# dt projection with channels on partitions, and the router's column sums folded before their matmul

A Trainium2 kernel in raw Bass, reviewed for correctness before it was run.

## The reference

~~~python
import math
import jax, jax.numpy as jnp
from jax import lax
import numpy as np
D_MODEL = 1024
BATCH = 1
SEQ = 512
DEPTH = 1
SSD_HEADDIM = 64
SSD_HEADS = 24
SSD_INNER = SSD_HEADS * SSD_HEADDIM
SSD_GROUPS = 4
SSD_STATE = 128
SSD_CONV = 5
SSD_CHUNK = 128
SSD_BC = 2 * SSD_GROUPS * SSD_STATE
XBC_DIM = SSD_INNER + SSD_BC
S5_GROUP = 16
S5_WIDTH = 768
S5_GROUPS = S5_WIDTH // S5_GROUP
S5_STATE = 64
N_BRANCHES = 2
IN_COLS = SSD_INNER + XBC_DIM + 2 * SSD_HEADS + S5_WIDTH + N_BRANCHES * D_MODEL
SPLITS = (SSD_INNER, SSD_INNER + XBC_DIM, SSD_INNER + XBC_DIM + 2 * SSD_HEADS,
          SSD_INNER + XBC_DIM + 2 * SSD_HEADS + S5_WIDTH)
N_EXPERTS = 16
EXPERT_FF = 2816
CAPACITY_FACTOR = 2
DEEPNORM_ALPHA = (2.0 * DEPTH) ** 0.25
DEEPNORM_BETA = (8.0 * DEPTH) ** -0.25
LN_EPS = 1e-5
RMS_EPS = 1e-5
F32 = jnp.float32
kernel_name = "hybrid_ssd_s5_ec_moe_deepnorm"
def _layer_norm(x, g, b):
    xf = x.astype(F32)
    mu = jnp.mean(xf, -1, keepdims=True)
    var = jnp.mean(jnp.square(xf - mu), -1, keepdims=True)
    return ((xf - mu) * lax.rsqrt(var + LN_EPS) * g.astype(F32) + b.astype(F32)).astype(x.dtype)
def _dwconv_centred(x, w, b):
    k = w.shape[0]
    y = lax.conv_general_dilated(x, w[:, None, :].astype(x.dtype), window_strides=(1,),
                                 padding=[(k // 2, k // 2)],
                                 dimension_numbers=('NWC', 'WIO', 'NWC'),
                                 feature_group_count=x.shape[-1])
    return y + b.astype(x.dtype)
def _ssd_scan(xh, dt, a, bm, cm):
    bsz, l, h, p = xh.shape
    g, n = bm.shape[-2:]
    hg = h // g
    q = SSD_CHUNK
    c = l // q
    xdt = (xh.astype(F32) * dt[..., None]).reshape(bsz, c, q, g, hg, p)
    bc = bm.astype(F32).reshape(bsz, c, q, g, n)
    cc = cm.astype(F32).reshape(bsz, c, q, g, n)
    cs = jnp.cumsum((dt * a).reshape(bsz, c, q, g, hg), axis=2)
    seg = cs[:, :, :, None] - cs[:, :, None, :]
    mask = jnp.tril(jnp.ones((q, q), bool))[None, None, :, :, None, None]
    decay = jnp.where(mask, jnp.exp(jnp.where(mask, seg, 0.0)), 0.0)
    cb = jnp.einsum('bcqgn,bcsgn->bcqsg', cc, bc)
    wts = cb[..., None] * decay
    y_diag = jnp.einsum('bcqsgh,bcsghp->bcqghp', wts, xdt)
    last = cs[:, :, -1:]
    xw = xdt * jnp.exp(last - cs)[..., None]
    states = jnp.einsum('bcsgn,bcsghp->bcghpn', bc, xw)
    chunk_decay = jnp.exp(last[:, :, 0])
    def step(carry, inp):
        st, dec = inp
        return carry * dec[..., None, None] + st, carry
    init = jnp.zeros((bsz, g, hg, p, n), F32)
    _, prev = lax.scan(step, init, (jnp.moveaxis(states, 1, 0), jnp.moveaxis(chunk_decay, 1, 0)))
    prev = jnp.moveaxis(prev, 0, 1)
    y_off = jnp.einsum('bcqgn,bcghpn->bcqghp', cc, prev) * jnp.exp(cs)[..., None]
    return (y_diag + y_off).reshape(bsz, l, h, p)
def _ssd_branch(z, xbc, dt_raw, conv_w, conv_b, a_log_f, a_log_b, dt_bias_f, dt_bias_b,
                d_skip, norm_g, w_out):
    bsz, l, _ = z.shape
    xbc = jax.nn.silu(_dwconv_centred(xbc, conv_w, conv_b))
    xs, bm, cm = jnp.split(xbc, [SSD_INNER, SSD_INNER + SSD_BC // 2], axis=-1)
    xh = xs.reshape(bsz, l, SSD_HEADS, SSD_HEADDIM)
    bm = bm.reshape(bsz, l, SSD_GROUPS, SSD_STATE)
    cm = cm.reshape(bsz, l, SSD_GROUPS, SSD_STATE)
    dt_f_raw, dt_b_raw = jnp.split(dt_raw.astype(F32), 2, axis=-1)
    dt_f = jax.nn.softplus(dt_f_raw + dt_bias_f.astype(F32))
    dt_b = jax.nn.softplus(dt_b_raw + dt_bias_b.astype(F32))
    a_f = -jnp.exp(a_log_f.astype(F32))
    a_b = -jnp.exp(a_log_b.astype(F32))
    flip = lambda t: jnp.flip(t, axis=1)
    y_f = _ssd_scan(xh, dt_f, a_f, bm, cm)
    y_b = flip(_ssd_scan(flip(xh), flip(dt_b), a_b, flip(bm), flip(cm)))
    y = y_f + y_b + xh.astype(F32) * d_skip.astype(F32)[:, None]
    y = y.reshape(bsz, l, SSD_INNER) * jax.nn.silu(z.astype(F32))
    y = y.reshape(bsz, l, SSD_GROUPS, SSD_INNER // SSD_GROUPS)
    y = y * lax.rsqrt(jnp.mean(y * y, -1, keepdims=True) + RMS_EPS)
    y = y.reshape(bsz, l, SSD_INNER) * norm_g.astype(F32)
    return y.astype(z.dtype) @ w_out
def _s5_direction(ug, a_re, a_im, log_step, b_re, b_im):
    lam = lax.complex(a_re.astype(F32), a_im.astype(F32))
    step = jnp.exp(log_step.astype(F32))[:, None]
    a_bar = jnp.exp(lam * step)
    b_bar = ((a_bar - 1.0) / lam)[..., None] * lax.complex(b_re.astype(F32), b_im.astype(F32))
    bu = jnp.einsum('blgk,gpk->blgp', ug.astype(F32).astype(jnp.complex64), b_bar)
    a_seq = jnp.broadcast_to(a_bar, (1, ug.shape[1]) + a_bar.shape)
    def combine(e1, e2):
        a1, b1 = e1
        a2, b2 = e2
        return a2 * a1, a2 * b1 + b2
    _, states = lax.associative_scan(combine, (a_seq, bu), axis=1)
    return states
def _s5_branch(u, a_re_f, a_im_f, log_step_f, a_re_b, a_im_b, log_step_b,
               b_re, b_im, c_re, c_im, d_skip, w_glu_a, w_glu_b):
    bsz, l, _ = u.shape
    ug = u.reshape(bsz, l, S5_GROUPS, S5_GROUP)
    s_f = _s5_direction(ug, a_re_f, a_im_f, log_step_f, b_re, b_im)
    s_b = jnp.flip(_s5_direction(jnp.flip(ug, 1), a_re_b, a_im_b, log_step_b, b_re, b_im), 1)
    c = lax.complex(c_re.astype(F32), c_im.astype(F32))
    y = jnp.real(jnp.einsum('blgp,gkp->blgk', s_f + s_b, c)).reshape(bsz, l, S5_WIDTH)
    y = y + u.astype(F32) * d_skip.astype(F32)
    y = jax.nn.gelu(y).astype(u.dtype)
    return (y @ w_glu_a) * jax.nn.sigmoid(y @ w_glu_b)
def _expert_choice_ffn(x, w_router, w_e1, w_e3, w_e2):
    bsz, n, d = x.shape
    cap = CAPACITY_FACTOR * n // N_EXPERTS
    aff = jax.nn.softmax((x @ w_router).astype(F32), axis=-1)
    gate, idx = lax.top_k(jnp.swapaxes(aff, 1, 2), cap)
    xin = jax.vmap(lambda xb, ib: xb[ib])(x, idx)
    hid = jax.nn.silu(jnp.einsum('becd,edf->becf', xin, w_e1)) * jnp.einsum('becd,edf->becf', xin, w_e3)
    y = jnp.einsum('becf,efd->becd', hid, w_e2) * gate[..., None].astype(x.dtype)
    flat_idx = (idx + (jnp.arange(bsz, dtype=idx.dtype) * n)[:, None, None]).reshape(-1)
    out = jax.ops.segment_sum(y.reshape(-1, d), flat_idx, num_segments=bsz * n)
    return out.reshape(bsz, n, d)
def _layer(h, w_in, conv_w, conv_b, ssd_a_log_f, ssd_a_log_b, ssd_dt_bias_f, ssd_dt_bias_b,
           ssd_d, ssd_norm_g, w_out_ssd, s5_a_re_f, s5_a_im_f, s5_log_step_f, s5_a_re_b,
           s5_a_im_b, s5_log_step_b, s5_b_re, s5_b_im, s5_c_re, s5_c_im, s5_d, w_glu_a, w_glu_b,
           w_o, ln1_g, ln1_b, w_router, w_e1, w_e3, w_e2, ln2_g, ln2_b):
    proj = h @ w_in
    z, xbc, dt_raw, u, gates = jnp.split(proj, SPLITS, axis=-1)
    y_a = _ssd_branch(z, xbc, dt_raw, conv_w, conv_b, ssd_a_log_f, ssd_a_log_b,
                      ssd_dt_bias_f, ssd_dt_bias_b, ssd_d, ssd_norm_g, w_out_ssd)
    y_b = _s5_branch(u, s5_a_re_f, s5_a_im_f, s5_log_step_f, s5_a_re_b, s5_a_im_b, s5_log_step_b,
                     s5_b_re, s5_b_im, s5_c_re, s5_c_im, s5_d, w_glu_a, w_glu_b)
    g_a, g_b = jnp.split(gates, 2, axis=-1)
    mix = jax.nn.sigmoid(g_a) * y_a + jax.nn.sigmoid(g_b) * y_b
    h = _layer_norm(DEEPNORM_ALPHA * h + mix @ w_o, ln1_g, ln1_b)
    h = _layer_norm(DEEPNORM_ALPHA * h + _expert_choice_ffn(h, w_router, w_e1, w_e3, w_e2), ln2_g, ln2_b)
    return h
def setup_inputs(seed: int = 0) -> dict:
    key = jax.random.key(seed)
    ks = iter(jax.random.split(key, 48))
    L_ = DEPTH
    def nrm(shape, scale):
        return jax.random.normal(next(ks), (L_,) + shape, F32) * scale
    def unif(shape, lo, hi):
        return jax.random.uniform(next(ks), (L_,) + shape, F32, lo, hi)
    def dt_bias():
        dt = jnp.exp(unif((SSD_HEADS,), math.log(1e-3), math.log(1e-1)))
        return dt + jnp.log(-jnp.expm1(-dt))
    a_im_base = jnp.pi * jnp.arange(S5_STATE, dtype=F32)
    inp = {}
    inp["x"] = jax.random.normal(next(ks), (BATCH, SEQ, D_MODEL), F32)
    inp["w_in"] = nrm((D_MODEL, IN_COLS), D_MODEL ** -0.5)
    inp["conv_w"] = nrm((SSD_CONV, XBC_DIM), SSD_CONV ** -0.5)
    inp["conv_b"] = nrm((XBC_DIM,), 0.01)
    inp["ssd_a_log_f"] = jnp.log(unif((SSD_HEADS,), 1.0, 16.0))
    inp["ssd_a_log_b"] = jnp.log(unif((SSD_HEADS,), 1.0, 16.0))
    inp["ssd_dt_bias_f"] = dt_bias()
    inp["ssd_dt_bias_b"] = dt_bias()
    inp["ssd_d"] = 1.0 + nrm((SSD_HEADS,), 0.1)
    inp["ssd_norm_g"] = 1.0 + nrm((SSD_INNER,), 0.02)
    inp["w_out_ssd"] = nrm((SSD_INNER, D_MODEL), SSD_INNER ** -0.5)
    inp["s5_a_re_f"] = -0.5 + nrm((S5_GROUPS, S5_STATE), 0.01)
    inp["s5_a_im_f"] = a_im_base + nrm((S5_GROUPS, S5_STATE), 0.01)
    inp["s5_log_step_f"] = unif((S5_GROUPS,), math.log(1e-3), math.log(1e-1))
    inp["s5_a_re_b"] = -0.5 + nrm((S5_GROUPS, S5_STATE), 0.01)
    inp["s5_a_im_b"] = a_im_base + nrm((S5_GROUPS, S5_STATE), 0.01)
    inp["s5_log_step_b"] = unif((S5_GROUPS,), math.log(1e-3), math.log(1e-1))
    inp["s5_b_re"] = nrm((S5_GROUPS, S5_STATE, S5_GROUP), (2 * S5_GROUP) ** -0.5)
    inp["s5_b_im"] = nrm((S5_GROUPS, S5_STATE, S5_GROUP), (2 * S5_GROUP) ** -0.5)
    inp["s5_c_re"] = nrm((S5_GROUPS, S5_GROUP, S5_STATE), S5_STATE ** -0.5)
    inp["s5_c_im"] = nrm((S5_GROUPS, S5_GROUP, S5_STATE), S5_STATE ** -0.5)
    inp["s5_d"] = nrm((S5_WIDTH,), 1.0)
    inp["w_glu_a"] = nrm((S5_WIDTH, D_MODEL), S5_WIDTH ** -0.5)
    inp["w_glu_b"] = nrm((S5_WIDTH, D_MODEL), S5_WIDTH ** -0.5)
    inp["w_o"] = nrm((D_MODEL, D_MODEL), DEEPNORM_BETA * D_MODEL ** -0.5)
    inp["ln1_g"] = 1.0 + nrm((D_MODEL,), 0.02)
    inp["ln1_b"] = nrm((D_MODEL,), 0.02)
    inp["w_router"] = nrm((D_MODEL, N_EXPERTS), D_MODEL ** -0.5)
    inp["w_e1"] = nrm((N_EXPERTS, D_MODEL, EXPERT_FF), D_MODEL ** -0.5)
    inp["w_e3"] = nrm((N_EXPERTS, D_MODEL, EXPERT_FF), D_MODEL ** -0.5)
    inp["w_e2"] = nrm((N_EXPERTS, EXPERT_FF, D_MODEL), DEEPNORM_BETA * EXPERT_FF ** -0.5)
    inp["ln2_g"] = 1.0 + nrm((D_MODEL,), 0.02)
    inp["ln2_b"] = nrm((D_MODEL,), 0.02)
    return inp
def reference(x, w_in, conv_w, conv_b, ssd_a_log_f, ssd_a_log_b, ssd_dt_bias_f, ssd_dt_bias_b,
              ssd_d, ssd_norm_g, w_out_ssd, s5_a_re_f, s5_a_im_f, s5_log_step_f, s5_a_re_b,
              s5_a_im_b, s5_log_step_b, s5_b_re, s5_b_im, s5_c_re, s5_c_im, s5_d, w_glu_a, w_glu_b,
              w_o, ln1_g, ln1_b, w_router, w_e1, w_e3, w_e2, ln2_g, ln2_b):
    h = x
    for i in range(DEPTH):
        h = _layer(h, w_in[i], conv_w[i], conv_b[i], ssd_a_log_f[i], ssd_a_log_b[i],
                   ssd_dt_bias_f[i], ssd_dt_bias_b[i], ssd_d[i], ssd_norm_g[i], w_out_ssd[i],
                   s5_a_re_f[i], s5_a_im_f[i], s5_log_step_f[i], s5_a_re_b[i], s5_a_im_b[i],
                   s5_log_step_b[i], s5_b_re[i], s5_b_im[i], s5_c_re[i], s5_c_im[i], s5_d[i],
                   w_glu_a[i], w_glu_b[i], w_o[i], ln1_g[i], ln1_b[i], w_router[i], w_e1[i],
                   w_e3[i], w_e2[i], ln2_g[i], ln2_b[i])
    return h
_drawn_inputs = setup_inputs
def setup_inputs(seed=0):
    import zlib
    import numpy as np
    out = dict(_drawn_inputs(seed))
    spreads = {}
    factors = {'conv_b': 8.0,
     'ssd_d': 3.826,
     'ssd_norm_g': 21.216,
     's5_a_re_f': 64.0,
     's5_a_im_f': 49.064,
     's5_log_step_f': 46.264,
     's5_a_re_b': 64.0,
     's5_a_im_b': 47.632,
     's5_log_step_b': 46.096,
     's5_b_re': 46.56,
     's5_b_im': 46.424,
     's5_c_re': 47.352,
     's5_c_im': 46.072,
     'ln1_b': 2.742,
     'ln2_g': 24.356,
     'ln2_b': 23.056,
     'w_glu_b': 18.232,
     's5_d': 2.925,
     'w_glu_a': 2.694}
    for name, (base, spread) in spreads.items():
        noise = np.random.default_rng([zlib.crc32(name.encode()), seed]).standard_normal(out[name].shape)
        drawn = base * np.exp(spread * noise) if base else spread * noise
        out[name] = __import__('jax').numpy.asarray(drawn.astype(out[name].dtype))
    for name, factor in factors.items():
        out[name] = (out[name] * factor).astype(out[name].dtype)
    return out
~~~

## The kernel before

This version passed the check below.

Parts that the change does not touch are left out, as marked.

~~~python
from contextlib import ExitStack
import numpy as np
import concourse.bass as bass
from concourse import mybir
F32 = mybir.dt.float32
ALU = mybir.AluOpType
ACT = mybir.ActivationFunctionType
AX = mybir.AxisListType
P = 128
D_MODEL, SEQ = 1024, 512
KT = D_MODEL // P
TT = SEQ // P
HEADS, HEADDIM, GROUPS = 24, 64, 4
HG = HEADS // GROUPS
GI = HG * HEADDIM
INNER = HEADS * HEADDIM
XBC = INNER + 2 * GROUPS * P
CONV = 5
S5_W, S5_K, S5_P = 768, 16, 64
S5_G = S5_W // S5_K
GP = S5_G // 2
T = 4
NC = SEQ // T
PARAMS = 24
QB = 4
NQ = GP // QB
FINE = 16
COL_Z, COL_XBC = 0, INNER
COL_DT = COL_XBC + XBC
COL_U = COL_DT + 2 * HEADS
COL_GA = COL_U + S5_W
COL_GB = COL_GA + D_MODEL
EXPERTS, FF = 16, 2816
CAP = 2 * SEQ // EXPERTS
PAIRS = EXPERTS // 2
HALF_FF = FF // 2
BANKS = [(512 * i, min(512, HALF_FF - 512 * i)) for i in range(3)]
RUN = (4, 4, 11)
ROW_WORDS = (FF, FF, D_MODEL)
LANDINGS = 18
U_SLICES = (0, 1, 4, 6)
ALPHA = 2.0 ** 0.25
EPS = 1e-5
TWO_PI = 2 * np.pi
# ... lines 45 to 47 left out
ROUND = 12582912.0
PI_LIM = 3.1415925
# ... lines 50 to 112 left out
def encoder(nc, A, out):
    SL = weight_slices()
    PIECES = expert_pieces()
    piece_size = [(r1 - r0) * ROW_WORDS[w] for x, w, j, r0, r1 in PIECES]
    piece_of = {(x, w, j, r): i for i, (x, w, j, r0, r1) in enumerate(PIECES) for r in range(r0, r1)}
    FIRST_GATE = 4
    FIRST_XBC = FIRST_GATE + 4
    FIRST_Z = FIRST_XBC + XBC // 512
    GATES = 4 * TT
    EARLY = 2
    FILLS = GATES + 4
    fills_before = [EARLY + 3 * q for q in range(NQ)] + [FILLS]
    fill_bank = lambda t: (4, 7)[(t - EARLY) % 3 % 2]
    FIRST_MIX = FIRST_Z + GROUPS
    NW = 2
    w_dram = {"w_in": A["w_in"][0], "w_out": A["w_out_ssd"][0], "glu_a": A["w_glu_a"][0],
              "glu_b": A["w_glu_b"][0], "w_o": A["w_o"][0]}
    u_dram = nc.dram_tensor("u_scratch", (S5_W, T, NC), F32, kind="Internal").ap()
    y_dram = nc.dram_tensor("y_scratch", (S5_W, T, NC), F32, kind="Internal").ap()
    g_dram = nc.dram_tensor("gate_scratch", (4, P, TT, 512), F32, kind="Internal").ap()
    cum_dram = nc.dram_tensor("cumulative_scratch", (2, TT * HEADS, P), F32, kind="Internal").ap()
    toep_dram = nc.dram_tensor("toeplitz_scratch", (S5_W, (2 * T - 1) * S5_K), F32, kind="Internal").ap()
    with ExitStack() as ctx:
        WORDS = 57040
        arena = ctx.enter_context(nc.sbuf_tensor("arena", [P, WORDS], F32))
        ps = ctx.enter_context(nc.psum_tensor("ps", [P, 8, 512], F32))
        def sem(name):
            return ctx.enter_context(nc.semaphore(name))
        C = Space(arena, 0, 2440)
# ... lines 142 to 155 left out
        R = Space(arena, C0, W0)
# ... lines 157 to 159 left out
        H = Space(arena, top, W0)
        yT = H.take(INNER // P, SEQ)
        s5_end = H.at
        ysT = H.take(S5_W // P, SEQ)
        w_r, logit_rows = H.take(2, KT, EXPERTS), H.take(2, EXPERTS)
        uT = ysT
        S = Space(arena, R.at, s5_end)
        x_nat = S.take(TT, D_MODEL)
        vbd = x_nat.rearrange("p a b -> p (a b)").rearrange("p (n g d r c) -> p n g d r c", n=2, g=QB, d=2, r=2)
        U = S.take(GP, NC)
        M = S.take(GP, P)
# ... lines 171 to 178 left out
        small = S.take(31, 2, GP)
        pt = S.take(2, 2, 2, GP, T + 1)
        toep = S.take(QB, 2 * T - 1, S5_K, parts=2 * S5_K)
        eye2, d_diag, d_col = S.take(S5_K, parts=32), S.take(GP, S5_K, parts=32), S.take(GP, parts=32)
        LEVELS = 7
        rot = S.take(2, LEVELS, 2, GP)
        pool_tmp = S.take(2, QB * NC)
        fine, coarse = S.take(2, 2 * GP, FINE), S.take(2, 2 * GP, NC // FINE)
        cos_t, sin_t = S.take(2, QB, NC), S.take(2, QB, NC)
        zr, zi, t1, t2 = (S.take(QB, NC) for _ in range(4))
        E = Space(arena, S.at, s5_end)
        b_raw, c_nat = E.take(2, GP, S5_K), E.take(GP // 8, 2, P)
        par_raw = E.take(6, P, parts=GP)
        ls_raw = E.take(2, 2, parts=GP)
        vec_a, vec_b, vec_d = E.take(P, parts=120), E.take(P, parts=INNER // P + 2 * KT), E.take(2 * S5_K, parts=GP)
        rot_flat = [rot[:, r].rearrange("p l d g -> p (l d g)") for r in range(2)]
        X = S.take(2, 2, 2, QB, NC)
        y5 = S.take(QB * NC)
        gstage = S.take(512)
        xraw0 = S.take(4, SEQ + CONV - 1)
        toep_raw = S.take(512, parts=2 * S5_K)
        ang, ang_half = y5[:, 0:LEVELS * 2 * GP], gstage[:, 0:LEVELS * 2 * GP]
        Z_AHEAD = 2
        S = Space(arena, R.at, top)
        xs = S.take(TT, INNER)
        bn = S.take(TT, GROUPS * P)
        bT, cT = S.take(GROUPS, SEQ), S.take(GROUPS, SEQ)
        zg_odd, zg_even = S.take(TT, GI), S.take(TT, GI)
        zg = (zg_even, zg_odd)
        ty5 = Space(arena, S.at - TT * GI, top).take(S5_W // P, SEQ)
        st = S.take(2, 2, TT - 1, GI)
        xw = S.take(2, GI)
        ty = S.take(5, GI)
        rms = S.take(2, 4)
        S2 = Space(arena, S.at, top)
        xraw = S2.take(4, SEQ + CONV - 1)
        cacc = S2.take(4, SEQ)
        xc = S2.take(4, SEQ)
        S = Space(arena, S.at, top)
        dmat, emat, gmat = S.take(2, HG, P), S.take(HG, P), S.take(2, HG, P)
        S = Space(arena, S2.at - 4 * SEQ, top)
        diff_f, diff_b = S.take(HG, P), S.take(HG, P)
        bc_prod = S.take(SEQ)
        cum_rows = S.take(2, 2, HG, P)
        state_bank = (2, 3)
        S = Space(arena, late_at, top)
# ... lines 225 to 240 left out
        HALF, GK, OK = SEQ // 2, 3, 6
        S = Space(arena, ring_at + 11640, top)
# ... lines 243 to 250 left out
        S = Space(arena, ring_at - TT * D_MODEL - 2 * 6 - TT * 4 - KT * P, ring_at)
# ... lines 252 to 273 left out
        S = Space(arena, small_at, mix_end)
# ... lines 275 to 285 left out
        S = Space(arena, S3.at, mix_end)
# ... lines 287 to 296 left out
        final_bank = ((0, 1), (2, 7), (3, 4), (5, 6))
        names = """b_loaded params_loaded broadcasts_loaded consts_ready xT_ps xT_copied vec_ps u_ps u_copied u_stored u_loaded
        dt_ps dt_abs dt_exp dt_ln da_ready seg_ps seg_exp ls_filled step_exp exponent_ready tanh_sin_done
        v_ready w_ready rot_angle rot_sin rot_ready gate_ps gate_copied g_stored sg_loaded bd_ready in_ready
        toep_ps toep_copied toep_built toep_stored toep_loaded wT_ps wT_copied F_ps par_ready conv_tap sel_built
# ... lines 302 to 305 left out
        var_ready std_ready h_ready xres_loaded ln_loaded hT_ps hT_copied wr_loaded logit_ps max_ready
        rexp_done aff_ready affT_ps late_consts threshold_ready threshold_ps over_ready slot_ps wr_scaled rows_ps
        sel_ready xin_ps xin_copied
        selT_ps selT_copied up_ps silu_half hid_ready hidT_ps hidT_copied y_ps ye_copied sc_ps acc_added piece_used ln2_var
# ... lines 310 to 313 left out
        cum_loaded = [sem(f"cum_loaded_{i}") for i in range(2)]
        piece_loaded = [sem(f"piece_loaded_{i}") for i in range(12)] + x_loaded + cum_loaded
        landed_before = [0] * 12 + [1] * TT + [GROUPS * TT // 2] * 2
        s = type("Sems", (), sems)
        w_rows = {n: w_dram[n] for n in w_dram}
        piece_released, n_used = [], 0
        for x, w, j, r0, r1 in PIECES:
            if j == 1 and r1 == RUN[w]:
                piece_released.append((s.up_ps, 3 * (2 * x + w + 1)) if w < 2 else (s.y_ps, x + 1))
            else:
                n_used += 1
                piece_released.append((s.piece_used, n_used))
        def landed(i):
            return piece_loaded[i % LANDINGS], 16 * (landed_before[i % LANDINGS] + piece_landings[i])
        block = ctx.enter_context(nc.Block())
        @block.sync
        def _(sp):
            for c in range(TT):
                sp.dma_start(x_nat[:, c], A["x"][0][P * c:P * c + P]).then_inc(x_loaded[c], 16)
            def released(i):
                if i < FIRST_GATE:
                    return (s.u_ps, U_SLICES[i + 1]) if i < 3 else (s.dt_ps, 1)
                if i < FIRST_XBC:
                    return s.gate_ps, TT * (i - FIRST_GATE + 1)
                if i < FIRST_Z:
                    return (s.xbc_ps, 4 * (i - FIRST_XBC)) if i > FIRST_XBC else (s.gate_ps, FILLS)
                if i < FIRST_MIX:
                    return s.z_ps, TT * (i - FIRST_Z + 1)
                if i == FIRST_MIX:
                    return s.mix_ps, TT
                half, j = divmod(i - FIRST_MIX, 4)
                m = 3 * half + min(j, 2)
                if j == 2:
                    return s.mix_ps, mix_at(m, 4)
                sp.wait_ge(s.terms_ready, terms_at(m, 4))
                return s.mix_ps, mix_at(m, 6)
            def slices(i0, i1):
                for i in range(i0, i1):
                    name, k0, nk, c0, w = SL[i]
                    if i >= NW:
                        sp.wait_ge(*released(i - NW))
                    src = w_rows[name].rearrange("(k p) n -> p k n", p=P)[:, k0:k0 + nk, c0:c0 + w]
                    sp.dma_start(wring[:, i % NW, 0:nk, 0:w], src).then_inc(slice_loaded[i % NW], 16)
# ... lines 357 to 374 left out
            slices(0, FIRST_GATE + 1)
            sp.dma_start(w_r[:, 0], A["w_router"][0].rearrange("(k p) e -> p k e", p=P)).then_inc(s.wr_loaded, 16)
            sp.wait_ge(s.u_stored, 16 * (S5_W // P))
            for b in range(2):
# ... lines 379 to 481 left out
        def _(pool):
# ... lines 483 to 488 left out
            pool.iota(chunk_no, pattern=[[1, NC]], base=0, channel_multiplier=0,
                      allow_small_or_imprecise_dtypes=True).then_inc(s.consts_ready, 1)
            pool.memset(bpad, 0.0).then_inc(s.maps_cleared, 1)
            pool.memset(wbd, 0.0).then_inc(s.maps_cleared, 1)
# ... lines 493 to 495 left out
            def rotated(out, x, y, ready=None):
                t = [pool_tmp[:, i, 0:out[0].shape[1] * int(np.prod(out[0].shape[2:]))] for i in range(2)]
                if len(out[0].shape) == 3:
                    t = [x_.rearrange("p (g c) -> p g c", g=out[0].shape[1]) for x_ in t]
# ... lines 500 to 513 left out
            def powers(table, level0):
                size = table.shape[3]
                n.done(pool.memset(table[:, 0, :, 0:1], 1.0))
                n.link(pool.memset(table[:, 1, :, 0:1], 0.0))
                m = 1
                while m < size:
                    k = level0 + m.bit_length() - 1
                    turn = [last(rot[:, r, k].rearrange("p d g -> p (d g)"), m) for r in range(2)]
                    rotated([table[:, r, :, m:2 * m] for r in range(2)], [table[:, r, :, 0:m] for r in range(2)], turn)
                    m *= 2
            def tables(q, d):
                gs = slice(GP * d + QB * q, GP * d + QB * q + QB)
                if q >= 1:
                    pool.wait_ge(s.X_ready, 2 * (q - 1) + d + 1)
                rotated([x[:, d].rearrange("p g (j i) -> p g j i", i=FINE) for x in (cos_t, sin_t)],
                        [mid2(fine[:, r, gs, :], NC // FINE) for r in range(2)],
                        [last(coarse[:, r, gs, :], FINE) for r in range(2)], s.tab_ready)
            pool.wait_ge(s.par_ready, 1)
            pool.wait_ge(s.wr_loaded, 16)
            n.link(pool.tensor_tensor(w_r[:, 1], w_r[:, 0], last(ln1_cols[:, 1], EXPERTS), ALU.mult))
            pool.tensor_tensor(w_r[:, 0], w_r[:, 0], last(ln1_cols[:, 0], EXPERTS), ALU.mult).then_inc(s.wr_scaled, 1)
            pool.wait_ge(s.rot_ready, 1)
            powers(fine, 0)
            powers(coarse, FINE.bit_length() - 1)
            maps_tmp = pool_tmp.rearrange("p a b -> p (a b)").rearrange("p (i c) -> p i c", i=4)
            for q in range(NQ):
                for d in range(2):
                    if d == 1 and q + 1 < NQ:
                        pool.wait_ge(s.v_ready, q + 2)
                    tables(q, d)
                    pool.wait_ge(s.tab_ready, 2 * q + d + 1)
                for q_ in ([1] if q == 0 else []) + ([q + 2] if q + 2 < NQ else []):
                    state_maps(pool, n, [maps_tmp[:, i, :] for i in range(4)], q_)
            def weighted_x(g, j):
                for d, c in ((0, j), (1, TT - 1 - j)):
                    i = 6 * g + 2 * j + d
                    if i >= 2:
                        pool.wait_ge(s.st_ps, i - 1)
                    h0 = d * HEADS + HG * g
                    pool.tensor_tensor(xw[:, d].rearrange("p (h w) -> p h w", h=HG),
                                       xs[:, c, GI * g:GI * g + GI].rearrange("p (h w) -> p h w", h=HG),
                                       last(w_end[:, c, h0:h0 + HG], HEADDIM), ALU.mult).then_inc(s.xw_ready, 1)
            def differences(i):
# ... lines 557 to 593 left out
            pool.iota(slot_no, pattern=[[1, CAP]], base=1, channel_multiplier=0,
                      allow_small_or_imprecise_dtypes=True).then_inc(s.late_consts, 1)
            pool.wait_ge(s.ln_loaded, 64)
            for c in range(TT - 1):
# ... lines 598 to 600 left out
        def _(act):
            n = Steps(act, s.act_step)
            def f(out, in_, func, **kw):
                return act.activation(out, in_, func, **kw)
            for d, side in enumerate("fb"):
                act.dma_start(par_raw[:, 3 * d, :], A["s5_a_re_" + side][0].rearrange("(g b) p -> g (b p)", b=2)).then_inc(s.params_loaded, 16)
# ... lines 607 to 614 left out
            act.dma_start(vec_a[100:120], A["conv_b"][0].rearrange("(t p) -> t p", p=P)).then_inc(s.params_loaded, 16)
            r0 = 0
            for name, rows in (("ssd_norm_g", INNER // P), ("ln1_g", KT), ("ln1_b", KT)):
                act.dma_start(vec_b[r0:r0 + rows], A[name][0].rearrange("(t p) -> t p", p=P)).then_inc(s.params_loaded, 16)
                r0 += rows
            act.dma_start(vec_d, A["s5_d"][0].rearrange("(g j) -> g j", j=2 * S5_K)).then_inc(s.params_loaded, 16)
            for d, side in enumerate("fb"):
                c = slice(d * HEADS, (d + 1) * HEADS)
                act.dma_start(dt_bias[:, c], A["ssd_dt_bias_" + side][0].partition_broadcast(P)).then_inc(s.broadcasts_loaded, 16)
                act.dma_start(a_neg[:, c], A["ssd_a_log_" + side][0].partition_broadcast(P)).then_inc(s.broadcasts_loaded, 16)
            act.dma_start(d_row, A["ssd_d"][0].partition_broadcast(P)).then_inc(s.broadcasts_loaded, 16)
            for r, name in enumerate(("s5_b_re", "s5_b_im")):
                act.dma_start(b_raw[:, r], A[name][0].rearrange("(g b) p k -> (b p) g k", b=2)).then_inc(s.b_loaded, 16)
            act.wait_ge(s.par_ready, 1)
            f(small[:, 0], par[:, :, 2, :], ACT.Exp).then_inc(s.step_exp, 1)
            act.wait_ge(s.exponent_ready, 1)
            f(small[:, 3], small[:, 1], ACT.Tanh, scale=0.5).then_inc(s.tanh_sin_done, 1)
            act.wait_ge(s.exponent_ready, 2)
            f(small[:, 5], small[:, 4], ACT.Sin)
            f(small[:, 6], small[:, 4], ACT.Sin, scale=0.5).then_inc(s.tanh_sin_done, 1)
            for c in range(S5_W // P):
                act.wait_ge(s.u_ps, c + 1)
                f(uT[:, c, :].rearrange("p (s c) -> p c s", s=T), ps[:, c % 2, :].rearrange("p (c s) -> p c s", s=T),
                  ACT.Copy).then_inc(s.u_copied, 1)
                act.wait_ge(s.u_copied, c + 1)
                act.dma_start(u_dram[P * c:P * (c + 1)], uT[:, c, :].rearrange("p (s c) -> p s c", s=T)).then_inc(s.u_stored, 16)
                if c == 3:
                    act.wait_ge(s.rot_angle, 1)
                    f(rot_flat[1], ang, ACT.Sin)
                    f(ang_half, ang, ACT.Sin, scale=0.5).then_inc(s.rot_sin, 1)
            act.wait_ge(s.dt_abs, 1)
            f(w_end[:, :, :], w_end[:, :, :], ACT.Exp, scale=-1.0).then_inc(s.dt_exp, 1)
            act.wait_ge(s.dt_exp, 1)
            f(w_end[:, :, :], w_end[:, :, :], ACT.Ln, bias=ones[:, 0:1]).then_inc(s.dt_ln, 1)
            act.wait_ge(s.broadcasts_loaded, 80)
            f(a_neg, a_neg, ACT.Exp).then_inc(s.dt_ln, 1)
            def input_blocks(q):
                act.wait_ge(s.w_ready, q + 1)
                if q >= 1:
                    act.wait_ge(s.wT_ps, QB * q)
                    act.wait_ge(s.toep_ps, q)
                for b in range(2):
                    p, c = slice(64 * b, 64 * b + 64), slice(64 * b, 64 * b + 64)
                    for d in range(2):
                        f(wbd[p, :, d, :, c], wc[p, :, d, :, :], ACT.Copy)
                        r = f(bpad[p, :, d, :, S5_K * b:S5_K * b + S5_K],
                              bbar[p, d, :, QB * q:QB * q + QB, :].rearrange("p r g k -> p g r k"), ACT.Copy)
                r.then_inc(s.in_ready, 1)
            def output_blocks(q):
# ... lines 664 to 666 left out
                for b in range(2):
                    p, c = slice(64 * b, 64 * b + 64), slice(64 * b, 64 * b + 64)
                    for d in range(2):
                        i0 = S5_K if d == 0 else 0
                        r = f(vbd[p, q % 2, :, d, :, c], vc[p, q % 2, :, d, :, i0:i0 + 64], ACT.Copy)
                r.then_inc(s.bd_ready, 1)
            def gate(t, bank):
# ... lines 674 to 679 left out
            def first_channels(t, bank):
                act.wait_ge(s.gate_ps, t + 1)
                f(xraw0[:, t - GATES, 2:2 + SEQ], ps[:, bank, :], ACT.Copy).then_inc(s.gate_copied, 1)
            def toeplitz_copied(q):
                act.wait_ge(s.toep_ps, q + 1)
                if q >= 1:
                    act.wait_ge(s.toep_built, q)
                f(toep_raw, ps[0:2 * S5_K, 4, :], ACT.Copy).then_inc(s.toep_copied, 1)
            act.wait_ge(s.maps_cleared, 3)
            input_blocks(0)
            output_blocks(0)
            gate(0, 0)
            act.wait_ge(s.rows_ps, 1)
            n.done(f(logit_rows.rearrange("p r e -> p (r e)"), ps[:, 7, 0:2 * EXPERTS], ACT.Copy))
            act.wait_ge(s.seg_ps, 1)
            H = HEADS
# ... lines 696 to 703 left out
            act.wait_ge(s.seg_ps, 2)
            f(y5[0:TT * H, 0:2 * P], ps[0:TT * H, 3, 0:2 * P], ACT.Copy).then_inc(s.seg_exp, 1)
            act.wait_ge(s.seg_exp, 2)
            act.dma_start(cum_dram.rearrange("d r q -> r d q"), y5[0:TT * H, 0:2 * P].rearrange("r (d q) -> r d q", d=2)).then_inc(s.cum_stored, 16)
# ... lines 708 to 714 left out
            for q in range(NQ):
                toeplitz_copied(q)
                for j in range(QB):
                    i = QB * q + j
                    act.wait_ge(s.wT_ps, i + 1)
                    if i >= 2:
                        act.wait_ge(s.F_ps, i - 1)
                    f(wT[:, i % 2].rearrange("p a b -> p (a b)"), ps[:, 5 + i % 2, :], ACT.Copy).then_inc(s.wT_copied, 1)
                if 1 <= q < NQ - 1:
                    input_blocks(q + 1)
# ... lines 725 to 744 left out
            for b in range(1, XBC // 512 + 1):
                for j in range(4):
                    i = 4 * b + j
                    if i < 20:
# ... lines 749 to 752 left out
                        else:
                            act.wait_ge(s.conv_done, 4 * b)
                        f(xraw[:, j, 2:2 + SEQ], ps[:, 5 + j if i < 6 else i % 2, :], ACT.Copy).then_inc(s.xbc_raw, 1)
                    if b == 1:
                        conv_gate(0, j)
                for j in range(4):
                    i = 4 * (b - 1) + j
                    if i < 16:
                        act.wait_ge(s.nat_ps, i + 1)
                        src = ps[:, 2 + i % 2, :].rearrange("p (c w) -> p c w", c=TT)
                        dst = xs[:, :, P * i:P * i + P] if i < 12 else bn[:, :, P * (i - 12):P * (i - 11)]
                        f(dst, src, ACT.Copy).then_inc(s.nat_copied, 1)
                if b < XBC // 512:
                    for j in range(4):
# ... lines 767 to 817 left out
            def first_product_copied(m):
                act.wait_ge(s.mix_ps, mix_at(m, 1))
                if m >= 2:
                    act.wait_ge(s.quarter_sums, sums_at(m - 1, 5))
                f(one, product(m, P1), ACT.Copy).then_inc(s.one_copied, 1)
            for m in range(1, 4):
                first_product_copied(m)
# ... lines 825 to 831 left out
            def mix_transposed(c):
                for j in range(2):
                    act.wait_ge(s.mixT_ps, 2 * c + j + 1)
                    if c >= 2:
                        act.wait_ge(s.wo_ps, 2 * (c - 1))
                    f(mixT[:, c % 2, 4 * j:4 * j + 4, :].rearrange("p a b -> p (a b)"), ps[:, 2 * j, :], ACT.Copy).then_inc(s.mixT_copied, 1)
            def deviation(c):
                act.wait_ge(s.var_ready, c + 1)
                f(mv[:, c, 2:3], mv[:, c, 1:2], ACT.Sqrt, bias=eps_col).then_inc(s.std_ready, 1)
            def x_transposed(c):
                for j in range(2):
                    act.wait_ge(s.hT_ps, 2 * c + j + 1)
                    if c >= 1:
                        act.wait_ge(s.logit_ps, c)
                    f(hT[:, 4 * j:4 * j + 4, :].rearrange("p a b -> p (a b)"), ps[:, x_bank(c, j), :], ACT.Copy).then_inc(s.hT_copied, 1)
            def exponents(c):
                act.wait_ge(s.max_ready, c + 1)
# ... lines 849 to 861 left out
            def token_rows(x):
                act.wait_ge(s.xin_ps, 2 * x + 1)
                f(tok_rows(x), ps[:, 7, :], ACT.Copy).then_inc(s.xin_copied, 1)
            def token_columns(x):
                act.wait_ge(s.xin_ps, 2 * x + 2)
                e = x % 2
                f(xin[:, :, 64 * e:64 * e + 64].rearrange("q (j t) a -> q t j a", j=2),
                  ps[:, 3, :].rearrange("q (t j a) -> q t j a", t=4, j=2), ACT.Copy).then_inc(s.xin_copied, 1)
            def gated(x):
                for i, (c0, w) in enumerate(BANKS):
                    act.wait_ge(s.up_ps, 6 * x + i + 1)
                    f(hid[:, c0:c0 + w], ps[:, i, 0:w], ACT.Silu).then_inc(s.silu_half, 1)
            def hidden_columns(x):
                for i, (c0, w) in enumerate(BANKS):
                    act.wait_ge(s.hidT_ps, 3 * x + i + 1)
                    f(hidT[:, 4 * i:4 * i + w // P, :].rearrange("p a b -> p (a b)"), ps[:, 3 + i, 0:w], ACT.Copy).then_inc(s.hidT_copied, 1)
            def expert_rows(x):
                e = x % 2
# ... lines 880 to 882 left out
                for n_ in range(2 if x + 1 < EXPERTS else 1):
                    f(ye[64 * e:64 * e + 64, 512 * n_:512 * n_ + 512], ps[64 * n_:64 * n_ + 64, 6, :], ACT.Copy).then_inc(s.ye_copied, 1)
            token_rows(0)
            token_columns(0)
            for x in range(EXPERTS):
# ... lines 888 to 893 left out
                if x % 2 == 0:
                    act.wait_ge(s.selT_ps, p + 1)
                    f(selgT.rearrange("p a b -> p (a b)"), ps[:, 2, :], ACT.Copy).then_inc(s.selT_copied, 1)
                expert_rows(x)
                if x == 0:
                    for i, name in enumerate(("ln2_g", "ln2_b")):
                        act.dma_start(lnrow[:, i, :], A[name][0].partition_broadcast(P)).then_inc(s.ln_loaded, 16)
            for c in range(TT):
                act.wait_ge(s.ln2_var, c + 1)
                f(mv[:, c, 2:3], mv[:, c, 1:2], ACT.Sqrt, bias=eps_col).then_inc(s.ln2_std, 1)
                if c < TT - 1:
                    act.wait_ge(s.ln2_rows, 2 * c + 2)
                    act.wait_ge(s.ln2_scale, c + 1)
                    f(acc[:, c, :], acc[:, c, :], ACT.Copy, scale=mv[:, c, 3:4]).then_inc(s.ln2_scaled, 1)
        @block.tensor
        def _(pe):
            def mm(out, lhsT, rhs, a, z):
                return pe.matmul(out, lhsT, rhs, start=a, stop=z)
            used = [0]
            def slice_wait():
                i = used[0]
                pe.wait_ge(slice_loaded[i % NW], 16 * (i // NW + 1))
                used[0] += 1
                return wring[:, i % NW]
            pe.wait_ge(s.consts_ready, 7)
            for i in range(2 * TT):
                c, j = divmod(i, 2)
                pe.wait_ge(x_loaded[c], 16)
                if i >= 2:
                    pe.wait_ge(s.xT_copied, i - 1)
                for k in range(4):
                    r = pe.transpose(ps[:, i % 2, P * k:P * k + P], x_nat[:, c, P * (4 * j + k):P * (4 * j + k + 1)], ident)
                r.then_inc(s.xT_ps, 1)
            def parameters_transposed():
                pe.wait_ge(s.params_loaded, 16 * PARAMS)
                pe.wait_ge(s.ls_filled, 1)
                for r in range(2):
                    for q in range(GP // 8):
                        pe.transpose(ps[:, 2 + r, P * q:P * q + P], c_nat[:, q, r, :], ident)
                for i in range(6):
                    pe.transpose(ps[:, 4, GP * i:GP * i + GP], par_raw[:, i, :], ident[0:GP, 0:GP])
                pe.transpose(ps[:, 4, 144:264], vec_a, ident[0:120, 0:120])
                pe.transpose(ps[:, 4, 264:292], vec_b, ident[0:28, 0:28])
                pe.transpose(ps[0:2 * S5_K, 4, 292:316], vec_d, ident[0:GP, 0:GP]).then_inc(s.vec_ps, 1)
            pe.wait_ge(s.xT_copied, KT)
            for i in range(S5_W // P):
                if i in U_SLICES:
                    w, i0 = slice_wait(), i
                if i == 1:
                    parameters_transposed()
                if i >= 2:
                    pe.wait_ge(s.u_copied, i - 1)
                for k in range(KT):
                    r = mm(ps[:, i % 2, :], w[:, k, P * (i - i0):P * (i - i0) + P], xT[:, k, :], k == 0, k == KT - 1)
                r.then_inc(s.u_ps, 1)
            w = slice_wait()
            for c in range(TT):
                for k in range(KT):
                    r = mm(ps[:, 5, 48 * c:48 * c + 48], xT[:, k, P * c:P * c + P], w[:, k, 0:48], k == 0, k == KT - 1)
            r.then_inc(s.dt_ps, 1)
            gate_w = [None]
            def gate(t, bank):
                if t % TT == 0:
                    gate_w[0] = slice_wait()
                c = t % TT
                for k in range(KT):
                    r = mm(ps[:, bank, :], xT[:, k, P * c:P * c + P], gate_w[0][:, k, :], k == 0, k == KT - 1)
                r.then_inc(s.gate_ps, 1)
            def first_channels(t, bank):
                if t == GATES:
                    gate_w[0] = slice_wait()
                j = t - GATES
                for k in range(KT):
                    r = mm(ps[:, bank, :], gate_w[0][:, k, P * j:P * j + P], xT[:, k, :], k == 0, k == KT - 1)
                r.then_inc(s.gate_ps, 1)
            pe.wait_ge(s.u_copied, 6)
            for t in range(2):
                gate(t, t % 2)
            pe.wait_ge(s.wr_scaled, 1)
            for k in range(KT):
                r = mm(ps[:, 7, 0:2 * EXPERTS].rearrange("p (r e) -> p r e", r=2), ones, w_r[:, :, k, :], k == 0, k == KT - 1)
            r.then_inc(s.rows_ps, 1)
            pe.wait_ge(s.da_ready, 1)
            H = HEADS
            for i, (m, c0) in enumerate(((m_le, 0), (m_ge, H), (m_gt, 0), (m_lt, H))):
                mm(ps[:, 5, 96 * i:96 * i + 96].rearrange("p (c h) -> p c h", c=TT), m, da[:, :, c0:c0 + H], True, True)
            mm(ps[:, 6, 0:8 * H].rearrange("p (c h) -> p c h", c=TT), ones, da, True, True).then_inc(s.seg_ps, 1)
            def toeplitz(q):
                pe.wait_ge(s.in_ready, q + 1)
                pe.wait_ge(s.v_ready, q + 1)
                if q >= 1:
                    pe.wait_ge(s.toep_copied, q)
                    pe.wait_ge(s.gate_copied, fills_before[q])
                for d in range(2):
                    i0 = 0 if d == 0 else S5_K
                    for g in range(QB):
                        at = (d * QB + g) * 64
                        for r in range(2):
                            ins = mm(ps[0:32, 4, at:at + 64], bpad[:, g, d, r, :], vc[:, q % 2, g, d, r, i0:i0 + 64], r == 0, r == 1)
                ins.then_inc(s.toep_ps, 1)
            def states(q):
                pe.wait_ge(s.in_ready, q + 1)
                pe.wait_ge(s.u_loaded, 16 * 2 * T)
# ... lines 997 to 1001 left out
                for g in range(QB + 1):
                    if g < QB:
# ... lines 1004 to 1006 left out
                        for k in range(4):
                            r = pe.transpose(ps[:, 5 + i % 2, P * k:P * k + P], wbd[:, g, k // 2, k % 2, :], ident)
                        r.then_inc(s.wT_ps, 1)
                    if g >= 1:
# ... lines 1011 to 1046 left out
            for b in range(1, XBC // 512 + 1):
                if b < XBC // 512:
                    w = slice_wait()
                    for j in range(4):
                        i = 4 * b + j
# ... lines 1052 to 1076 left out
            def added_states(g, j):
                for d, c in ((0, j), (1, TT - 1 - j)):
                    i = 6 * g + 2 * j + d
                    pe.wait_ge(s.xw_ready, i + 1)
                    if i >= 2:
                        pe.wait_ge(s.carried, i - 1)
                    mm(ps[:, state_bank[d], 0:GI], bn[:, c, P * g:P * g + P], xw[:, d, :], True, True).then_inc(s.st_ps, 1)
            def scores(i):
                g, c = divmod(i, TT)
# ... lines 1086 to 1092 left out
                q = slice(P * c, P * c + P)
                mm(ps[:, 4, 0:P], bT[:, g, q], cT[:, g, q], True, True).then_inc(s.cb_ps, 1)
            def y_products(i):
                g, c = divmod(i, TT)
# ... lines 1097 to 1131 left out
            def mix_products(m):
                a, b = factors(m)
                sa, tb = (lhs_out, rhs_out) if m % 3 == 2 else ([lhs_glu[:, j] for j in range(4)], [rhs_glu[:, j] for j in range(4)])
                slice_wait()
                if m >= 2:
                    pe.wait_ge(*taken(max(m - 2, 0), 3))
# ... lines 1138 to 1148 left out
                if m % 3 == 2:
                    slice_wait()
                pe.wait_ge(*taken(m - 1, 0))
                mix_product(m, P2, a[0][1], b[1][0])
# ... lines 1153 to 1158 left out
                mix_product(m, P4, a[1][1], tb[3])
            w = slice_wait()
            pe.wait_ge(s.xbc_raw, 16)
            z_tile(0, 0, w)
# ... lines 1163 to 1170 left out
            for i in range(GROUPS * TT):
# ... lines 1172 to 1179 left out
                if i + Z_AHEAD < GROUPS * TT:
                    if (i + Z_AHEAD) % TT == 0:
                        w = slice_wait()
                    z_tile(*divmod(i + Z_AHEAD, TT), w)
                else:
                    if c == TT - 2:
                        pe.wait_ge(s.ysT_ready, S5_W // P)
                        mix_w.append(slice_wait())
                    mix_tile(c - (TT - 2), mix_w[0])
            pe.wait_ge(s.z_silu, GROUPS * TT)
# ... lines 1190 to 1209 left out
            def out_product(c, between, late):
# ... lines 1211 to 1215 left out
                for j in range(2):
                    if c == 0:
                        w_o.append(slice_wait())
                    for k in range(KT):
                        r = mm(ps[:, o_bank[c % 2][j], :], mixT[:, c % 2, k, :], w_o[j][:, k, :], k == 0, k == KT - 1)
# ... lines 1221 to 1241 left out
            def affinities_transposed(c):
                pe.wait_ge(s.aff_ready, c + 1)
                if c == 0:
                    pe.wait_ge(s.mixT_copied, 2 * TT)
                pe.transpose(ps[0:EXPERTS, 2, P * c:P * c + P], aff[:, c, :], ident).then_inc(s.affT_ps, 1)
            def between(c):
                x_transposed(c, 1)
# ... lines 1249 to 1264 left out
            pe.wait_ge(s.max_ready, TT)
            pe.transpose(ps[:, 5, 0:EXPERTS], threshold.to_broadcast([EXPERTS, P]), ident[0:EXPERTS, 0:EXPERTS]).then_inc(s.threshold_ps, 1)
            pe.wait_ge(s.late_consts, 2)
            pe.wait_ge(s.over_ready, 2)
# ... lines 1269 to 1272 left out
            pe.wait_ge(s.over_ready, 3)
            mm(counts[:, :, 1, :], ones_l, first(above, TT), False, True).then_inc(s.slot_ps, 1)
            def weight_row(x, w, j, r):
                i = piece_of[x, w, j, r]
# ... lines 1277 to 1338 left out
            def scatter(p):
                for k in range(2 * TT):
# ... lines 1341 to 1343 left out
                    else:
                        pe.wait_ge(s.acc_added, 2 * TT * p + k - 1)
                    mm(ps[:, 6 + k % 2, :], selgT[:, c, :], ye[:, 512 * j:512 * j + 512], True, True).then_inc(s.sc_ps, 1)
            def gates_transposed(p):
                pe.wait_ge(s.sel_ready, p + 1)
# ... lines 1349 to 1383 left out
            for c in range(TT):
                if c == TT - 1:
                    sum_so_far(c, 1)
                for j in range(2):
                    mm(ps[:, final_bank[c][j], :], selgT[:, c, :], ye[:, 512 * j:512 * j + 512], False, True).then_inc(s.sc_ps, 1)
        @block.vector
        def _(dve):
# ... lines 1391 to 1526 left out
            state_maps(dve, n, [x.rearrange("p g c -> p (g c)")[:, 0:QB * 64] for x in (zr, zi, t1, t2)], 0)
            dve.wait_ge(s.dt_ps, 1)
            dve.wait_ge(s.broadcasts_loaded, 80)
            n.link(tt(dtime, ps[:, 5, 0:TT * 2 * HEADS].rearrange("p (c h) -> p c h", c=TT), first(dt_bias, TT), ALU.add))
# ... lines 1531 to 1544 left out
            def recur(q, d):
# ... lines 1546 to 1549 left out
                F = [ps[:, 2 * d + r, :].rearrange("p (g c) -> p g c", g=QB) for r in range(2)]
# ... lines 1551 to 1563 left out
                L = NC - 1
# ... lines 1565 to 1896 left out
NAMES = ["x", "w_in", "conv_w", "conv_b", "ssd_a_log_f", "ssd_a_log_b", "ssd_dt_bias_f", "ssd_dt_bias_b", "ssd_d",
# ... lines 1898 to 1900 left out
def kernel(**inputs):
# ... lines 1902 to 1905 left out
    aps = {n: nc.dram_tensor(f"in_{n}", arrays[f"in_{n}"].shape, F32, kind="ExternalInput").ap() for n in NAMES}
    out = nc.dram_tensor("out", (1, SEQ, D_MODEL), F32, kind="ExternalOutput").ap()
# ... lines 1908 to 1910 left out
~~~

## The change

The dt projection becomes eight wide matmuls, with the 48 columns as the stationary operand and all 512 tokens moving. Its result is copied to SBUF and transposed back to token order, replacing 32 narrow matmuls. It is placed before the last u tile, so its weight-ring slot is released earlier. The router row sums are folded over the eight K tiles by GpSimd in spare scratch, so TensorE needs one matmul with `ones` instead of eight.

~~~diff
--- before.py
+++ after.py
@@ -196,8 +196,10 @@
         y5 = S.take(QB * NC)
         gstage = S.take(512)
         xraw0 = S.take(4, SEQ + CONV - 1)
         toep_raw = S.take(512, parts=2 * S5_K)
+        dt_rows = xraw0[0:2 * HEADS, 1, 2:2 + SEQ]
+        wr_sums = pool_tmp.rearrange("p a b -> p (a b)")[:, 0:7 * 2 * EXPERTS].rearrange("p (r k e) -> p r k e", r=2, k=7)
         ang, ang_half = y5[:, 0:LEVELS * 2 * GP], gstage[:, 0:LEVELS * 2 * GP]
         Z_AHEAD = 2
         S = Space(arena, R.at, top)
         xs = S.take(TT, INNER)
@@ -331,9 +333,9 @@
             for c in range(TT):
                 sp.dma_start(x_nat[:, c], A["x"][0][P * c:P * c + P]).then_inc(x_loaded[c], 16)
             def released(i):
                 if i < FIRST_GATE:
-                    return (s.u_ps, U_SLICES[i + 1]) if i < 3 else (s.dt_ps, 1)
+                    return s.u_ps, (1, 4, 7, 6)[i]
                 if i < FIRST_XBC:
                     return s.gate_ps, TT * (i - FIRST_GATE + 1)
                 if i < FIRST_Z:
                     return (s.xbc_ps, 4 * (i - FIRST_XBC)) if i > FIRST_XBC else (s.gate_ps, FILLS)
@@ -531,8 +533,12 @@
             pool.wait_ge(s.par_ready, 1)
             pool.wait_ge(s.wr_loaded, 16)
             n.link(pool.tensor_tensor(w_r[:, 1], w_r[:, 0], last(ln1_cols[:, 1], EXPERTS), ALU.mult))
             pool.tensor_tensor(w_r[:, 0], w_r[:, 0], last(ln1_cols[:, 0], EXPERTS), ALU.mult).then_inc(s.wr_scaled, 1)
+            pool.wait_ge(s.wr_scaled, 1)
+            n.link(pool.tensor_tensor(wr_sums[:, :, 3:7], w_r[:, :, 0:4], w_r[:, :, 4:8], ALU.add))
+            n.link(pool.tensor_tensor(wr_sums[:, :, 1:3], wr_sums[:, :, 3:5], wr_sums[:, :, 5:7], ALU.add))
+            pool.tensor_tensor(wr_sums[:, :, 0], wr_sums[:, :, 1], wr_sums[:, :, 2], ALU.add).then_inc(s.wr_scaled, 1)
             pool.wait_ge(s.rot_ready, 1)
             powers(fine, 0)
             powers(coarse, FINE.bit_length() - 1)
             maps_tmp = pool_tmp.rearrange("p a b -> p (a b)").rearrange("p (i c) -> p i c", i=4)
@@ -632,12 +638,15 @@
             act.wait_ge(s.exponent_ready, 2)
             f(small[:, 5], small[:, 4], ACT.Sin)
             f(small[:, 6], small[:, 4], ACT.Sin, scale=0.5).then_inc(s.tanh_sin_done, 1)
             for c in range(S5_W // P):
-                act.wait_ge(s.u_ps, c + 1)
+                if c == 5:
+                    act.wait_ge(s.u_ps, 6)
+                    f(dt_rows, ps[0:2 * HEADS, 5, :], ACT.Copy).then_inc(s.u_copied, 1)
+                act.wait_ge(s.u_ps, c + 1 + c // 5)
                 f(uT[:, c, :].rearrange("p (s c) -> p c s", s=T), ps[:, c % 2, :].rearrange("p (c s) -> p c s", s=T),
                   ACT.Copy).then_inc(s.u_copied, 1)
-                act.wait_ge(s.u_copied, c + 1)
+                act.wait_ge(s.u_copied, c + 1 + c // 5)
                 act.dma_start(u_dram[P * c:P * (c + 1)], uT[:, c, :].rearrange("p (s c) -> p s c", s=T)).then_inc(s.u_stored, 16)
                 if c == 3:
                     act.wait_ge(s.rot_angle, 1)
                     f(rot_flat[1], ang, ACT.Sin)
@@ -938,19 +947,23 @@
             pe.wait_ge(s.xT_copied, KT)
             for i in range(S5_W // P):
                 if i in U_SLICES:
                     w, i0 = slice_wait(), i
+                if i == 5:
+                    w_dt = slice_wait()
+                    for k in range(KT):
+                        r = mm(ps[0:2 * HEADS, 5, :], w_dt[:, k, 0:2 * HEADS], xT[:, k, :], k == 0, k == KT - 1)
+                    r.then_inc(s.u_ps, 1)
                 if i == 1:
                     parameters_transposed()
                 if i >= 2:
                     pe.wait_ge(s.u_copied, i - 1)
                 for k in range(KT):
                     r = mm(ps[:, i % 2, :], w[:, k, P * (i - i0):P * (i - i0) + P], xT[:, k, :], k == 0, k == KT - 1)
                 r.then_inc(s.u_ps, 1)
-            w = slice_wait()
+            pe.wait_ge(s.u_copied, 6)
             for c in range(TT):
-                for k in range(KT):
-                    r = mm(ps[:, 5, 48 * c:48 * c + 48], xT[:, k, P * c:P * c + P], w[:, k, 0:48], k == 0, k == KT - 1)
+                r = pe.transpose(ps[:, 5, 48 * c:48 * c + 48], dt_rows[:, P * c:P * c + P], ident[0:2 * HEADS, 0:2 * HEADS])
             r.then_inc(s.dt_ps, 1)
             gate_w = [None]
             def gate(t, bank):
                 if t % TT == 0:
@@ -965,15 +978,13 @@
                 j = t - GATES
                 for k in range(KT):
                     r = mm(ps[:, bank, :], gate_w[0][:, k, P * j:P * j + P], xT[:, k, :], k == 0, k == KT - 1)
                 r.then_inc(s.gate_ps, 1)
-            pe.wait_ge(s.u_copied, 6)
+            pe.wait_ge(s.u_copied, 7)
             for t in range(2):
                 gate(t, t % 2)
-            pe.wait_ge(s.wr_scaled, 1)
-            for k in range(KT):
-                r = mm(ps[:, 7, 0:2 * EXPERTS].rearrange("p (r e) -> p r e", r=2), ones, w_r[:, :, k, :], k == 0, k == KT - 1)
-            r.then_inc(s.rows_ps, 1)
+            pe.wait_ge(s.wr_scaled, 2)
+            mm(ps[:, 7, 0:2 * EXPERTS].rearrange("p (r e) -> p r e", r=2), ones, wr_sums[:, :, 0], True, True).then_inc(s.rows_ps, 1)
             pe.wait_ge(s.da_ready, 1)
             H = HEADS
             for i, (m, c0) in enumerate(((m_le, 0), (m_ge, H), (m_gt, 0), (m_lt, H))):
                 mm(ps[:, 5, 96 * i:96 * i + 96].rearrange("p (c h) -> p c h", c=TT), m, da[:, :, c0:c0 + H], True, True)
~~~

## The check

The check is the build for the chip, then a run in the instruction-level simulator with its race detector on. The run must end, and the outputs must be finite and agree with the reference within bounds. The ways it can end:

A. it passes
B. a data race: two accesses to the same memory (SBUF, PSUM or DRAM) that nothing orders, a PSUM bank conflict among them
C. a semaphore race: a wait that different increments can meet, or an increment or clear that is not ordered with a wait and can change what the wait sees
D. deadlock or hang: instructions wait on each other for ever, whether the build finds the cycle, the simulator stops, or the run times out
E. NaN or inf turns up in an output or on the way
F. wrong values: finite, but they differ from the reference by more than the check allows
G. a read of memory that was never written or still holds another tile's data, or an access out of bounds
H. the build refuses the kernel: no space, an operand or instruction that the hardware rules do not allow, or a check of the builder such as low-precision accumulation
I. the chip stops the program with an error

## The review, before the run

**Least trusted: `wr_sums` inside `pool_tmp`.**
- `wr_sums` is words 0 to 223 of `pool_tmp`. With layout (r, k, e) = (2, 7, 16), the slice `wr_sums[:, :, 0]` is words 0–15 and 112–127.
- Pool writes it and raises `wr_scaled` to 2. TensorE then reads it in `mm(ps[:, 7, 0:2 * EXPERTS]..., ones, wr_sums[:, :, 0], True, True)`. The write-to-read direction is ordered by `pe.wait_ge(s.wr_scaled, 2)`.
- The reverse direction is not. Right after the last add, Pool does `pool.wait_ge(s.rot_ready, 1)` and `powers(fine, 0)`.
- `powers` calls `rotated`, whose scratch is `pool_tmp[:, i, 0:out[0].shape[1] * ...]`. At m = 1 that is 48·1 words from word 0, which covers the r = 0 sums. At m = 4 it is 192 words, which covers the r = 1 sums at 112–127.
- Pool would need `rows_ps`, or something that follows it. The visible Pool code has no such wait, and the old code had no reason for one because TensorE then read `w_r`.
- `rot_ready` is unlikely to supply the order. It follows `rot_sin`, which ACT raises at `c == 3` of the u copies. `ang_half` lives in `gstage`, and ACT stages gates after `w_ready`, so the rotations are probably finished before the vector engine's `state_maps(..., 0)`. None of that depends on the rows matmul.
- Timing does not hide it. `w_r` is loaded only after `slices(0, FIRST_GATE + 1)`, so after `u_ps` 7. TensorE must then wait for slice 4 and run two gates of eight 512-column fp32 matmuls before it reads the sums. Pool needs only three small adds before it starts overwriting them.

**Weight ring.** The order of use is slice 0 (i=0), 1 (i=1–3), 2 (i=4, 5), 3 (dt, inside i=5). `u_ps` reads 1 after i=0, 4 after i=3, 5 after i=4, 6 after dt and 7 after i=5. The table `(1, 4, 7, 6)` matches each last use. Slice 3 waits for `u_ps` 4, which TensorE reaches without it, so there is no cycle.

**`u_copied`.** ACT raises 1–5 for c=0–4, 6 for dt and 7 for c=5. The wait `c + 1 + c // 5` gives 7 for c=5 on both semaphores. TensorE's `i - 1` waits reach at most 4, before the extra increment. The gates now wait for 7, so banks 0 and 1 are free.

**PSUM bank 5.** The dt matmul writes partitions 0–47, and ACT copies them after `u_ps` 6. The transposes overwrite the bank after `u_copied` 6. The vector engine reads after `dt_ps`, and the segment matmuls still wait for `da_ready`. Each transpose is a complete write, so no open accumulation group is disturbed, following the zero-region rule in the Trainium skill's "PSUM — Partial Sum Buffer".

**`dt_rows`.** It sits in row 1 of `xraw0`, columns 2–513. The E staging area takes about 2596 words, inside X's 4096, and `xraw0` starts 5120 words past the same base, so they do not overlap. `first_channels` refills the row only after `gate_ps` 18, long after the TensorE transposes. Hidden halo clears should touch only the edge columns; an unseen full clear would be a secondary risk.

**Shapes and numerics.** The transpose takes [48, 128] with a 48×48 identity and gives [128, 48], the layout the vector engine already reads. The fold gives k+4 pairs, then two sums, then one, so all eight tiles count once. Only fp32 rounding order changes.

**Pool's own chain.** Pool waits for `wr_scaled` 1 before reading `w_r`, and `n.link` separates the dependent adds.

If the overwrite did not stop the run, the router row constants would be wrong and expert selection would follow.

Chances: A 5%, B 87%, C 1%, D 1%, E 1%, F 3%, G 1%, H 1%, I 0%.

Forecast: B

## The result

The version failed with a data race.

~~~text
RaceCondition: Single-core race (core 0)
READ(arena) without proper synchronization with prior op WRITE(arena) which is Pool instruction #26, but this READ is only synchronized with Pool instructions through #22.
Prior Instruction I-596 :  PL TensorTensor out=[dt.float32@arena_set+30213:[[57040, 128], [1, 48]]] in=[dt.float32@arena_set+32005:[[57040, 128], [16, 48]], dt.float32@arena_set+29877:[[57040, 128], [1, 48]]] op=AluOpType.mult  update:S[pool_step]++1
Current Instruction I-2430 :  PE Matmult wait:S[wr_scaled]>=2 out=[dt.float32@ps_set+3584:[[4096, 128], [1, 32]]] in=[dt.float32@arena_set+30213:[[57040, 128], [112, 2], [1, 16]], dt.float32@arena_set+641:[[57040, 128], [1, 128]]] start_tensor_calc=True stop_tensor_calc=True tile_size=(128, 128) tile_position=(0, 0)  update:S[rows_ps]++1
~~~

## The repair

A later version passed the same check. Against the failing version:

~~~diff
--- before.py
+++ after.py
@@ -192,19 +192,19 @@
         ls_raw = E.take(2, 2, parts=GP)
         vec_a, vec_b, vec_d = E.take(P, parts=120), E.take(P, parts=INNER // P + 2 * KT), E.take(2 * S5_K, parts=GP)
         rot_flat = [rot[:, r].rearrange("p l d g -> p (l d g)") for r in range(2)]
         X = S.take(2, 2, 2, QB, NC)
         y5 = S.take(QB * NC)
         gstage = S.take(512)
         xraw0 = S.take(4, SEQ + CONV - 1)
         toep_raw = S.take(512, parts=2 * S5_K)
         dt_rows = xraw0[0:2 * HEADS, 1, 2:2 + SEQ]
-        wr_sums = pool_tmp.rearrange("p a b -> p (a b)")[:, 0:7 * 2 * EXPERTS].rearrange("p (r k e) -> p r k e", r=2, k=7)
+        wr_sums = xraw0[:, 2, 2:2 + 7 * 2 * EXPERTS].rearrange("p (r k e) -> p r k e", r=2, k=7)
         ang, ang_half = y5[:, 0:LEVELS * 2 * GP], gstage[:, 0:LEVELS * 2 * GP]
         Z_AHEAD = 2
         S = Space(arena, R.at, top)
         xs = S.take(TT, INNER)
         bn = S.take(TT, GROUPS * P)
         bT, cT = S.take(GROUPS, SEQ), S.take(GROUPS, SEQ)
         zg_odd, zg_even = S.take(TT, GI), S.take(TT, GI)
         zg = (zg_even, zg_odd)
         ty5 = Space(arena, S.at - TT * GI, top).take(S5_W // P, SEQ)
~~~

## Why

**The fault.** The change places `wr_sums` in words 0 to 223 of `pool_tmp` (7 · 2 · 16 = 224). Pool uses the same words as scratch for every `rotated` call: `pool_tmp[:, i, 0:out[0].shape[1] * int(np.prod(out[0].shape[2:]))]`.

Pool fills `wr_sums` with three adds, and the last one raises `wr_scaled` to 2. TensorE waits for that value and then reads `wr_sums[:, :, 0]`. This orders Pool's adds before the read. Nothing orders the read before Pool's next use of the words. Pool's next printed lines are `pool.wait_ge(s.rot_ready, 1)` and `powers(fine, 0)`, and neither waits for `rows_ps`.

**The message, decoded.**
- The read starts at word 30213 with pattern `[112, 2], [1, 16]`. That is `wr_sums[:, :, 0]`: seven blocks of 16 separate its two rows. So `pool_tmp` begins at 30213.
- `pool_tmp` has 2 · 4 · 128 = 1024 words, so `fine` begins at 31237, and its r = 1 half 48 · 16 = 768 words later, at 32005. That is the first input of the Pool instruction; its step of 16 is `FINE`.
- `rot` takes 2 · 7 · 48 = 672 words just before `pool_tmp`, from 29541. Its r = 1, level 0 entry is at 29541 + 336 = 29877, the second input.
- The writer is therefore a product in the m = 1 trip of `powers(fine, 0)`. Its 48 words cover the r = 0 sums in words 0 to 15. By the code, the m = 4 trip uses 192 words and would also reach the r = 1 sums at 112 to 127.
- "only synchronized with Pool instructions through #22" fits the wait on `wr_scaled`: it covers Pool up to its second increment and nothing later. The write is #26.

The previous version had no such hazard here. TensorE then read `w_r`, which no printed Pool line writes again after the scaling.

**The repair.** Its single line moves `wr_sums` to `xraw0[:, 2, 2:2 + 7 * 2 * EXPERTS]`. Pool's rotations no longer write there.

The next printed writer of those words is ACT, in `first_channels` for row 2, where t = GATES + 2 = 18. It waits for `gate_ps` 19. TensorE raises that with a matmul that comes after the rows matmul in its program, since only gates 0 and 1 precede the rows matmul. ACT's program also has `act.wait_ge(s.rows_ps, 1)` directly after `gate(0, 0)`. Each of these waits puts the overwrite after the read, so the repair removes the hazard and does not merely quiet the check.

Columns 2 to 225 leave the edge columns alone, and row 2 does not meet `dt_rows` in row 1.

**Not involved.** The ring table `(1, 4, 7, 6)`, the extra `u_copied` and `u_ps` counts, the dt matmul with its transposes, and the fold itself are unchanged in the version that passed.

A wait on `rows_ps` before `powers` should also order the two, but it would hold Pool's tables behind TensorE's first gates (not run).

**Not settled.** The run stopped at the race, so no wrong output was shown. What else #23 to #25 are depends on lines left out.

## On a chip

It would very likely do harm: no printed semaphore keeps Pool from replacing the sums before TensorE reads them, and the Trainium skill's architecture page says the engines run in parallel and synchronize only through semaphores. The row constants copied to `logit_rows` would then be partition sums of Pool's scratch values instead of the router's column sums. This rests on the code and that page; no chip run is shown.

## The review in hindsight

The review was right in letter, buffer and pair of instructions. The deciding step was to look past the ordered write-to-read direction and ask what Pool does next with the same words: "At m = 1 that is 48·1 words from word 0, which covers the r = 0 sums." The tool reported a product of that trip, writing those 48 words. The review also named the missing order correctly: "Pool would need `rows_ps`, or something that follows it."

One small flaw lies in the timing argument, "Pool needs only three small adds before it starts overwriting them". After the load lands, Pool also has two scaling multiplies, and `powers` issues two memsets before its first product. This does not affect the verdict, because the race rests on the missing order and not on the timing.

The secondary doubt, a full clear of `xraw0` in unseen code, is put to rest by the later version, which keeps `dt_rows` there and passes.

## What to carry to other kernels

When a result is placed in an engine's scratch, check both directions: the reader must wait for the writer, and the scratch's next user must wait for the reader. Of the producer's own instructions, a semaphore from producer to consumer covers at most those up to its increment, so follow the producer's next lines and compare word ranges. When choosing spare space, prefer words whose next writer already waits on something that follows the read, as the repair does here, and check that their earlier users are ordered before the new write.
